# A change to a kernel

A Trainium2 kernel in raw Bass. Each change is traced through the code before it is run; then its result is given, and at the end why.

## The inputs

From the reference program:

~~~python
D_MODEL = 1024
BATCH = 1
SEQ = 1024
DEPTH = 1
DEC_BATCH = 8
DEC_SEQ = 8
PAST_LEN = 8192
PAGE_SIZE = 128
RET_HEADS = 8
RET_DK = 64
RET_DV = D_MODEL // RET_HEADS
RET_CHUNK = 128
ROPE_BASE = 10000.0
LRU_WIDTH = D_MODEL
LRU_BLOCKS = 16
LRU_BW = LRU_WIDTH // LRU_BLOCKS
CONV_W = 4
LRU_C = 8.0
PEER_HEADS = 8
PEER_NKEYS = 128
PEER_N = PEER_NKEYS * PEER_NKEYS
PEER_DKEY = 256
PEER_HALF = PEER_DKEY // 2
PEER_TOPK = 16
PEER_BLOCK = 128
Q_W = RET_HEADS * RET_DK
V_W = RET_HEADS * RET_DV
IN_WIDTH = 2 * Q_W + 2 * V_W + 2 * LRU_WIDTH + 2 * D_MODEL
EPS = 1e-6
kernel_name = "hybrid_retention_rglru_peer_adaln_step"
F32 = jnp.float32
_drawn_inputs = setup_inputs
def setup_inputs(seed: int = 0) -> dict:
    key = jax.random.key(seed)
    ks = jax.random.split(key, 32)
    nrm = lambda k, shape, s: jax.random.normal(k, shape, F32) * s
    gain = lambda k, shape: 1.0 + 0.05 * jax.random.normal(k, shape, F32)
    a0 = jax.random.uniform(ks[17], (DEPTH, LRU_WIDTH), F32, minval=0.9, maxval=0.999)
    return {
        "x_prompt": nrm(ks[0], (BATCH, SEQ, D_MODEL), 1.0),
        "x_sample": nrm(ks[1], (DEC_BATCH, DEC_SEQ, D_MODEL), 1.0),
        "c_prompt": nrm(ks[2], (BATCH, D_MODEL), 1.0),
        "c_sample": nrm(ks[3], (DEC_BATCH, D_MODEL), 1.0),
        "state_ret": nrm(ks[4], (DEPTH, DEC_BATCH, RET_HEADS, RET_DK, RET_DV), 0.5),
        "state_lru": nrm(ks[5], (DEPTH, DEC_BATCH, LRU_WIDTH), 0.5),
        "state_conv": nrm(ks[6], (DEPTH, DEC_BATCH, CONV_W - 1, LRU_WIDTH), 1.0),
        "w_ada": nrm(ks[7], (DEPTH, D_MODEL, 6 * D_MODEL), 0.5 * D_MODEL ** -0.5),
        "b_ada": nrm(ks[8], (DEPTH, 6 * D_MODEL), 0.01),
        "norm1_w": gain(ks[9], (DEPTH, D_MODEL)),
        "w_in": nrm(ks[10], (DEPTH, D_MODEL, IN_WIDTH), D_MODEL ** -0.5),
        "ret_gn_w": gain(ks[11], (DEPTH, V_W)),
        "conv_w": nrm(ks[12], (DEPTH, CONV_W, LRU_WIDTH), CONV_W ** -0.5),
        "conv_b": nrm(ks[13], (DEPTH, LRU_WIDTH), 0.01),
        "lru_wa": nrm(ks[14], (DEPTH, LRU_BLOCKS, LRU_BW, LRU_BW), LRU_BW ** -0.5),
        "lru_ba": nrm(ks[15], (DEPTH, LRU_WIDTH), 0.01),
        "lru_wx": nrm(ks[16], (DEPTH, LRU_BLOCKS, LRU_BW, LRU_BW), LRU_BW ** -0.5),
        "lru_bx": nrm(ks[18], (DEPTH, LRU_WIDTH), 0.01),
        "lru_lambda": jnp.log(a0) - jnp.log1p(-a0),
        "w_out": nrm(ks[19], (DEPTH, D_MODEL, D_MODEL), D_MODEL ** -0.5),
        "norm2_w": gain(ks[20], (DEPTH, D_MODEL)),
        "peer_wq": nrm(ks[21], (DEPTH, D_MODEL, PEER_HEADS * PEER_DKEY), D_MODEL ** -0.5),
        "peer_k1": nrm(ks[22], (DEPTH, PEER_NKEYS, PEER_HALF), PEER_HALF ** -0.5),
        "peer_k2": nrm(ks[23], (DEPTH, PEER_NKEYS, PEER_HALF), PEER_HALF ** -0.5),
        "peer_u": nrm(ks[24], (DEPTH, PEER_N, D_MODEL), D_MODEL ** -0.5),
        "peer_v": nrm(ks[25], (DEPTH, PEER_N, D_MODEL), 1.0),
        "final_norm_w": gain(ks[26], (D_MODEL,)),
    }
def setup_inputs(seed=0):
    import zlib
    import numpy as np
    out = dict(_drawn_inputs(seed))
    spreads = {}
    factors = {'ret_gn_w': 3.738, 'lru_ba': 24.815, 'lru_bx': 8.0}
    for name, (base, spread) in spreads.items():
        noise = np.random.default_rng([zlib.crc32(name.encode()), seed]).standard_normal(out[name].shape)
        drawn = base * np.exp(spread * noise) if base else spread * noise
        out[name] = __import__('jax').numpy.asarray(drawn.astype(out[name].dtype))
    for name, factor in factors.items():
        out[name] = (out[name] * factor).astype(out[name].dtype)
    return out
~~~

## The kernel

This version passes the check below. Parts that the changes do not touch are left out, as marked.

~~~python
import math
from contextlib import ExitStack
import numpy as np
import concourse.bass as bass
from concourse import mybir
F32 = mybir.dt.float32
U32 = mybir.dt.uint32
BF16 = mybir.dt.bfloat16
ALU = mybir.AluOpType
ACT = mybir.ActivationFunctionType
AX = mybir.AxisListType.X
P = 128
D = 1024
KC = D // P
SEQ = 1024
NB, NS = 8, 8
TS = NB * NS
# ... lines 18 to 20 left out
H = 8
DK = 64
CONV = 4
HIST = CONV - 1
# ... lines 25 to 29 left out
NKEY = 128
# ... lines 31 to 33 left out
BANK = 512
STAIRS = ((0, 1, 16, 0), (1, 1, 8, 16), (2, 2, 5, 24), (4, 4, 3, 34), (8, 8, 1, 46))
NCAND = 54
ADA_W = 512
ADA_CH = ADA_W // P
NSLAB = 6 * D // ADA_W
EARLY = (2, 3, 0, 1)
# ... lines 41 to 44 left out
GT = 2 * P
NGRP = SEQ // GT
SG = 0
XG = ((0, GT + TS), (GT + TS, GT), (2 * GT + TS, GT), (3 * GT + TS, GT))
PW = 2 * NKEY
HK = NKEY // 2
VB, SB, VD = 4, 4, 6
QB = P // SB
NSU = H // 2
# ... lines 54 to 56 left out
TKU = 17
NU = SEQ + TS
FIRST_Q, LAST_Q = -2, 4 * NGRP - 3
SLOTS = 14
# ... lines 61 to 70 stand in the diff
def steps(row):
    _, n0, n1, m0, m1, count = row
    pieces = (m1 - m0) * NPIECE
    for j in range(count):
        yield (range(m0 * NPIECE + pieces * j // count, m0 * NPIECE + pieces * (j + 1) // count),
               range(n0 + (n1 - n0) * j // count, n0 + (n1 - n0) * (j + 1) // count))
def placed():
    done, read = [], []
    for row in stages():
# ... lines 80 to 86 left out
def tables():
# ... lines 88 to 90 left out
    half = DK // 2
# ... lines 92 to 105 left out
    scale = DK ** -0.5
# ... lines 107 to 122 left out
        self.sample = sample
        self.base = 0 if sample else H
# ... lines 125 to 136 left out
class Chain:
    def __init__(self, eng, sem):
        self.eng, self.sem, self.base, self.k, self.off = eng, sem, 0, 0, None
    def __call__(self, ins):
        self.k += 1
        ins.then_inc(self.sem, 1)
        at = self.base + self.k
# ... lines 144 to 149 left out
        self.base, self.k, self.off = self.base + n * self.per, 0, None
    def flat(self):
        self.base, self.k = self.base + self.k, 0
def program(nc, I, O, S):
    ctx = ExitStack()
    def sem(name):
        return ctx.enter_context(nc.semaphore(name))
    def sb(c, name, shape, dt=F32):
        return c.enter_context(nc.sbuf_tensor(name, shape, dt))
# ... lines 159 to 170 left out
    with ctx:
        vacc = ctx.enter_context(nc.psum_tensor("vacc", [P, KC, GT], F32))
        scat = [ctx.enter_context(nc.psum_tensor(f"scat{i}", [P, 512], F32)) for i in range(2)]
        tps = ctx.enter_context(nc.psum_tensor("tps", [P, 512], F32))
        nps = ctx.enter_context(nc.psum_tensor("nps", [P, 512], F32))
        vflat = vacc[:, :, :].rearrange("p k t -> p (k t)")
# ... lines 177 to 181 left out
        W = sb(ctx, "W", [P, NKEY, GT])
        flat = W[:, :, :].rearrange("p e t -> p (e t)")
        def carve(home, lo, shape):
            n = math.prod(shape[1:])
            ap = home[0:shape[0], lo:lo + n]
            names = "abcd"[:len(shape) - 1]
            if len(names) == 1:
                return ap
            return ap.rearrange(f"p ({' '.join(names)}) -> p {' '.join(names)}", **dict(zip(names[1:], shape[2:])))
        bump, top = [0], [NKEY * GT]
        def early_tile(shape):
            lo, n = bump[0], math.prod(shape[1:])
            bump[0] += n
            assert bump[0] <= top[0]
            return carve(flat, lo, shape)
        fnw = sb(ctx, "fnw", [P, KC])
        g1T, sh2T, gain2, g2T = (sb(ctx, n, [P, KC, 1 + NB]) for n in ("g1T", "sh2T", "gain2", "g2T"))
        ones = sb(ctx, "ones", [P, P])
        ident = sb(ctx, "ident", [P, P])
# ... lines 201 to 204 left out
        htok = sb(ctx, "htok", [P, 2, D])
# ... lines 206 to 216 left out
        oh2 = sb(ctx, "oh2", [P, 2, SB, NKEY], BF16)
        oh1 = sb(ctx, "oh1", [P, 2, SB // 2, HK, 2], BF16)
        oh1w = sb(ctx, "oh1w", [P, 2, 3, SB // 2, HK, 2], BF16)
# ... lines 220 to 226 left out
        dots = [sb(ctx, f"dots{u}", [P, P]) for u in range(3)]
# ... lines 228 to 234 left out
        wo = flat[:, bump[0]:bump[0] + KC * D].rearrange("p (k n) -> p k n", n=D)
# ... lines 236 to 239 left out
        bump[0] = KC * LATER + KC * D
        after_wo = bump[0]
        bump[0] = NKEY * GT - 3520
        top_wo = bump[0]
# ... lines 244 to 259 left out
        h0, c0 = carve(scr_, 576, [P, KC, NB]), carve(scr_, 640, [P, KC, NB * HIST])
        S0, Sout = carve(htok_, 0, [DK, NB, P]), carve(htok_, 1024, [DK, NB, P])
        w_in_sems = [sem(f"w_in{j}") for j in range(6)]
        wab_in, wo_in, wab_clear = sem("wab_in"), sem("wo_in"), sem("wab_clear")
        S0_in, S0_used, x_in, small_in = sem("S0_in"), sem("S0_used"), [sem("x_in0"), sem("x_in1")], sem("small_in")
# ... lines 265 to 281 left out
        zA, zB = Half(True), Half(False)
        bump[0] = after_wo
        ada = [early_tile([P, KC, ADA_W]) for u in range(len(EARLY) - 1)] + [ada_late]
        row = [early_tile([1 + NB, ADA_W]) for u in range(2)]
# ... lines 286 to 294 left out
        with nc.Block() as block:
# ... lines 296 to 357 left out
            def _(pe):
# ... lines 359 to 377 left out
                def turn(i):
                    u = i % 2
                    pe.wait_ge(row_ready, i + 1)
                    if i >= 2:
                        pe.wait_ge(mod_read, i - 1)
                    hold(pe)
                    for m in range(ADA_CH):
                        mm = pe.transpose(pk[:, u * 512 + m * 9:u * 512 + (m + 1) * 9], row[u][:, m * P:(m + 1) * P], ident[0:1 + NB, 0:1 + NB])
                    mm.then_inc(row_turned, 1)
# ... lines 387 to 438 left out
        def half_tiles(z):
# ... lines 440 to 457 left out
            else:
                assert bump[0] <= top_wo - 2 * NKEY
                z.rt = carve(flat, wo_rest, [P, nt, 2, DK])
                z.xr = carve(scr_, 0, [P, HIST + z.n])
                z.th, z.om, z.dsq = carve(x3_, 0, [P, n]), carve(x3_, n, [P, n]), carve(sqb_, 0, [P, n])
# ... lines 463 to 469 stand in the diff
        st_ready, st_free, var_free = sem("st_ready"), sem("st_free"), sem("var_free")
        qkv_ready, xr_ready, xr_used = sem("qkv_ready"), sem("xr_ready"), sem("xr_used")
        rope_ready, glru_ready, gret_ready, ga_ready, ga_used, gb_ready = (sem(n) for n in ("rope_ready", "glru_ready", "gret_ready", "ga_ready", "ga_used", "gb_ready"))
        xl_ready, r_ready, i_ready, th_ready, a_ready, m2_ready, mult_ready = (sem(n) for n in ("xl_ready", "r_ready", "i_ready", "th_ready", "a_ready", "m2_ready", "mult_ready"))
        qkT_ready, pT_ready, kz_ready, S_ready, Sout_ready, o_ready, d_ready, dsq_ready, sdv_ready = (sem(n) for n in ("qkT_ready", "pT_ready", "kz_ready", "S_ready", "Sout_ready", "o_ready", "d_ready", "dsq_ready", "sdv_ready"))
        mg_ready, mg_out, st_out, lo_out, f_done, slab_row = (sem(n) for n in ("mg_ready", "mg_out", "st_out", "lo_out", "f_done", "slab_row"))
        def mix_sync(sp, z, f, last):
# ... lines 477 to 497 left out
                    carry_load(sp, f + 1)
# ... lines 499 to 504 stand in the diff
        def carry_load(sp, f):
            sp.dma_start(zB.Sall[:, 0, :], S["st"][bass.ds(f, 1)].rearrange("o k v -> k (o v)")).then_inc(S0_in, 16)
# ... lines 507 to 903 left out
        with nc.Block() as block:
# ... lines 905 to 923 left out
            def _(pe):
                qkv_high(pe, zA, 0)
                qkv_low(pe, zA, 0)
# ... lines 927 to 932 stand in the diff
                v.sem_inc(f_done, 1)
                v.sem_inc(st_out, 32)
                v.sem_inc(mg_out, 16)
# ... lines 936 to 949 left out
                v.tensor_copy(sh2T[:, :, :], modT[:, SH2:SH2 + KC, :])
                v.tensor_copy(g2T[:, :, :], modT[:, G2:G2 + KC, :])
                v.tensor_copy(fnw[:, :], vec[:, V_FN, :])
# ... lines 953 to 977 stand in the diff
        h_in, v_in = [sem("h_in0"), sem("h_in1")], [sem(f"v_in{i}") for i in range(VB)]
        used, v_used, gelu_ready, tr4_ready, picks_ready, oh_ready, sc_ps, w_evac, vacc_ready, ev_ready = (sem("s4_" + n) for n in (
# ... lines 980 to 994 left out
        def scored(m):
            return m if m < H else H + m - NGRP * H if m >= NGRP * H else m + NSU
        def x2_end(g):
# ... lines 998 to 1014 stand in the diff
                    sp.dma_start(wq[j % 4][:, :, :].rearrange("p k n -> p (k n)"), I["wq"][j % (2 * H)]).then_inc(wq_in[j % 4], 16)
# ... lines 1016 to 1022 stand in the diff
                    sp.dma_start(htok[:, t % 2, :], S["hn2"][t]).then_inc(h_in[t % 2], 16)
# ... lines 1024 to 1028 left out
                def x3_load(g):
                    c0 = XG[g][0]
                    sp.dma_start(x3[:, :, :], S["x2"][:, :, c0:c0 + GT].rearrange("k p t -> p k t")).then_inc(x2g_in, 16)
# ... lines 1032 to 1038 stand in the diff
                x2_store(0)
                for j in range(6):
# ... lines 1041 to 1052 left out
                mix_sync(sp, zB, H - 1, True)
                sp.dma_start(O["conv"], convo[:, :, :]).then_inc(lo_out, 16)
# ... lines 1055 to 1075 stand in the diff
                sp.wait_ge(x2_out, 16 * NGRP)
                x3_load(0)
# ... lines 1078 to 1103 left out
            def _(g):
# ... lines 1105 to 1113 left out
                def reload(m):
# ... lines 1115 to 1117 left out
                    at = scored(m) - H
# ... lines 1119 to 1123 left out
                def product_at(m, x):
                    G, h, _ = unit(m)
                    at = min(done[m] + 3, (done + [NU])[m + 1] + 1) if x else done[m] + 1
# ... lines 1127 to 1140 left out
                for n in range(NU, NU + TS):
                    gather(n, I["peer_v"], NT - 1, n - NU)
            @block.vector
# ... lines 1144 to 1155 stand in the diff
                        dl_(v.tensor_tensor(tmp2.rearrange("p k (b t) -> p k b t", t=NS), scat[0][:, :].rearrange("p (k b t) -> p k b t", k=KC, t=NS),
# ... lines 1157 to 1163 stand in the diff
                        v.scalar_tensor_tensor(o[:, k, 0:GT], x[:, k, 0:GT], gain2[:, k, 0:1], rstd2[:, 0:GT], ALU.mult, ALU.mult).then_inc(scaled2, 1)
                    if g == SG:
                        shp = [P, KC, NB, NS]
                        t4, o4 = tmp2.rearrange("p k (b t) -> p k b t", t=NS), o[:, :, GT:].rearrange("p k (b t) -> p k b t", t=NS)
                        dl_(v.tensor_tensor(tmp2, x[:, :, GT:], bc(rstd2[:, GT:], 1, [P, KC, TS]), ALU.mult))
                        dl_(v.tensor_tensor(t4, t4, bc(gain2[:, :, 1:1 + NB], 3, shp), ALU.mult))
                        v.tensor_tensor(o4, t4, bc(sh2T[:, :, 1:1 + NB], 3, shp), ALU.add).then_inc(scaled2, 1)
# ... lines 1171 to 1195 left out
                def piece(x):
                    m, p = divmod(x, NPIECE)
                    G, h, nt = unit(m)
                    at = m * TKU
                    src = sc0[:, h, :] if G == 0 else scr[:, m % 2, :]
                    src = src.rearrange("p (t u n) -> p t u n", u=2, n=NKEY)
# ... lines 1202 to 1275 left out
                def vrow(n):
# ... lines 1277 to 1281 left out
                    v.scalar_tensor_tensor(acc[:, :], rows[:, s, :], dots[(NT - 1) % 3][:, c:c + 1], acc[:, :], ALU.mult, ALU.add).then_inc(used, 1)
                def tile_weights(t, n):
# ... lines 1284 to 1291 stand in the diff
                    dl_(v.tensor_scalar(n[1], e, NKEY - 1, None, ALU.bitwise_and))
# ... lines 1293 to 1298 stand in the diff
                    v.tensor_copy(e2s[:, us], tps[:, 2 * P:3 * P])
                    dl_(v.tensor_copy(d[:, :], tps[:, 0:P]))
                    for j in range(3):
# ... lines 1302 to 1304 left out
                        if j < 2:
                            dl_(ins)
# ... lines 1307 to 1317 stand in the diff
                        v.tensor_tensor(oh1[:, h, :, :, :], bc(iota4[:, half * HK:(half + 1) * HK, :], 1, shp),
                                        bc(e1s[:, k].rearrange("p (a n) -> p a n", n=2), 2, shp), ALU.is_equal).then_inc(eq_ready, 1)
                        v.wait_ge(eq_ready, b + 1)
                        shp = [P, 3, SB // 2, HK, 2]
                        v.tensor_tensor(oh1w[:, h, :, :, :, :], bc(oh1[:, h, :, :, :], 1, shp), bc(wpart[:, u * QB + j, :, :, :], 3, shp), ALU.mult).then_inc(oh_ready, 1)
                        for x in pieces:
                            piece(x)
                        for n in cols:
                            if n < NU:
                                dot(n)
                            else:
                                vrow(n)
# ... lines 1330 to 1342 left out
                def mixed_step(at):
                    for x in at[0]:
                        piece(x)
                    for n in at[1]:
                        dot(n)
                plan = stages()
# ... lines 1349 to 1361 left out
                for half in range(2):
                    if half:
                        ids(H - 1)
# ... lines 1365 to 1382 stand in the diff
                    if i >= 0 and q == 3:
# ... lines 1384 to 1413 left out
            @block.scalar
# ... lines 1415 to 1430 stand in the diff
                        act.wait_ge(s_ps, scored(8 * g + h - 1) + 1)
                    ins = act.activation(qh[u][:, :], scat[u][:, 0:GT], ACT.Copy)
# ... lines 1433 to 1435 left out
                def scores(m):
# ... lines 1437 to 1441 left out
                    at, n = scored(m) - H, nt * PW
# ... lines 1443 to 1445 left out
                    act.activation(scst[at % 2][:, 0:n], tps[:, lo:lo + n], ACT.Copy).then_inc(s_ready, 1)
                    act.wait_ge(s_ready, scored(m) + 1)
                    act.dma_start(S["sc"][spilled(m)][:, 0:n], scst[at % 2][:, 0:n]).then_inc(sp_out[at % 2], 16)
# ... lines 1449 to 1459 stand in the diff
                    act.wait_ge(tr_ready, 2 * SG + 3)
                    act.activation(stg[0][0:TS, :], vflat[0:TS, 0:D], ACT.Copy).then_inc(tr_free, 1)
                    act.wait_ge(tr_free, 2 * SG + 3)
# ... lines 1463 to 1472 left out
                def hot2(b0, u, i, q):
                    b, h = b0 + i * VB + q, q % 2
                    act.wait_ge(sc_ps, b + 1)
                    act.wait_ge(oh2_ready, b + 1)
                    for n in range(SB):
                        k = i * (VB * SB) + (u * P + q * SB + n)
                        ins = act.activation(dist[:, n, :], iota[:, :], ACT.Abs, bias=e2s[:, bass.ds(k, 1)], scale=-1.0)
# ... lines 1480 to 1489 stand in the diff
                    g, q4 = divmod(i, 4)
                    tile = u if i < 0 else 2 * g + u + (2 if q4 > 1 else 0)
                    act.wait_ge(picks_ready, tile + 1)
                    hold(act)
                    n = QB // VB
                    for q in range(2):
                        hot2(b0, u, 0, q)
                    for lo, hi in ((0, n // 2), (n // 2, n - 1)):
                        with act.Fori(lo, hi) as k:
                            for q in range(VB):
                                evacuate(b0, u, half, k, q)
                                hot2(b0, u, k, q + 2)
                        if lo == 0 and between is not None:
                            between()
                    for q in range(VB):
                        evacuate(b0, u, half, n - 1, q)
                        if q < 2:
                            hot2(b0, u, n - 1, q + 2)
                def squares(g, p):
# ... lines 1509 to 1511 left out
                    act.activation(sqb[:, :, :], x3[:, 4 * p:4 * p + 4, :], ACT.Square).then_inc(sq4_ready, 1)
# ... lines 1513 to 1530 stand in the diff
                act.wait_ge(x2_out, 16)
                act.wait_ge(hn_out[0], HN_OUT[8])
                for u in range(2):
# ... lines 1534 to 1550 stand in the diff
                        expo(g + 1)
                    quarter(4 * g, (lambda: squares(g - 1, 0)) if g else None)
# ... lines 1553 to 1571 left out
            @block.tensor
# ... lines 1573 to 1596 stand in the diff
                    pe.wait_ge(wq_in[j % 4], 16 * (j // 4 + 1))
                    if j >= 2:
                        pe.wait_ge(qh_ready, j - 1)
                    if g == SG:
# ... lines 1601 to 1607 stand in the diff
                    pe.wait_ge(s_ready, scored(m))
# ... lines 1609 to 1615 left out
                    else:
                        for u in range(2):
                            lo = (h % 2) * PW + u * NKEY
# ... lines 1619 to 1627 stand in the diff
                    hold(pe)
# ... lines 1629 to 1631 left out
                def turn(t):
                    pe.wait_ge(ef_ready, t + 1)
                    if t:
                        pe.wait_ge(picks_ready, t)
                    hold(pe)
# ... lines 1637 to 1650 stand in the diff
                    def block_steps(i, clear):
                        for s in range(VB):
                            pe.wait_ge(v_in[s], g * (16 * NKEY // VB) + i * 16 + (q4 * (16 * QB // VB) + 16))
                            e1 = slice(s, s + 1) if clear else bass.ds(i * VB + (q4 * QB + s), 1)
                            for k in range(KC):
                                if clear and s == 0 and g and k % 2 == 0:
                                    pe.wait_ge(ev_ready, 4 * g + k // 2 - 3)
                                mm = pe.matmul(vacc[:, k, :], vbuf[:, s, k * P:(k + 1) * P], W[:, e1, :].rearrange("p o t -> p (o t)"),
                                               start=(clear and s == 0 and k % 2 == 0), stop=False, skip_group_check=True)
                            mm.then_inc(v_used, 1)
                            if scattering:
                                batch(batch0(i4) + i * VB + s, s)
                    lo = 0
                    if q4 == 0:
                        block_steps(0, True)
                        lo = 1
# ... lines 1667 to 1694 stand in the diff
                pe.wait_ge(tr_free, 2 * SG + 3)
                pe.wait_ge(qh_ready, 16)
                qkv_high(pe, zB, 0)
                qkv_low(pe, zB, 0)
# ... lines 1699 to 1711 stand in the diff
                    pe.wait_ge(w_evac, batch0(4 * g) + 2)
                    quarter(4 * g, True)
# ... lines 1714 to 1744 left out
SCRATCH = {"mga": (KC, P, TA), "mgb": (KC, P, LATER), "st": (H, DK, P), "x2": (KC, P, T), "hn2": (NT, P, D), "sc": (NUNIT - H, P, 2 * PW)}
def kernel(**inputs):
# ... lines 1747 to 1755 left out
    cuts = [w[:, i * 64:(i + 1) * 64] for i in range(16)]
# ... lines 1757 to 1774 left out
    I = {k: nc.dram_tensor(f"in_{k}", v.shape, F32, kind="ExternalInput").ap() for k, v in arrays.items()}
    O = {k: nc.dram_tensor(f"out_{k}", s, F32, kind="ExternalOutput").ap() for k, s in OUTS.items()}
    S = {k: nc.dram_tensor(f"scratch_{k}", s, F32, kind="Internal").ap() for k, s in SCRATCH.items()}
# ... lines 1778 to 1785 left out
~~~

## The check

Each version is built for the chip and then run in the instruction-level simulator with its race detector on. The run must end, and the outputs must be finite and agree with the reference within bounds. A version can fail by a data race, a semaphore race, a deadlock, NaN or inf, wrong values, a read of memory that it has not written, or a refusal by the build. The simulator fills memory that was never written with NaN and refuses most reads of bytes that still belong to an earlier tile.

## Change 1, to the kernel above

~~~diff
--- before.py
+++ after.py
@@ -61,10 +61,10 @@
 ORDER = (0, 1, 8, 2, 3, 4, 5, 6, 7)
 def stages():
     rows = [("p", 0, 0, 0, 4, 4), ("y", 0, 12, 4, 5, 12), ("m", 12, 112, 5, 8, SLOTS * H // 2),
-            ("n", 112, 236, 8, 8, SLOTS * H // 2), ("z", 236, 2 * P, 8, 8, 20), ("r", 2 * P, 2 * P, 8, 11, 24),
-            ("s", 2 * P, 284, 11, 14, 28), ("t", 284, 316, 14, 16, 32)]
-    cuts = [316, 316, 340, 400] + [400 + (1024 - 400) * (i + 1) // 10 for i in range(10)] + [NU, NU + 64, NU + 64]
-    units = [16, 17, 18, 20, 22, 24, 26, 28, 30, 32, 33, 34, 35, 36, 36, 36, 36]
+            ("n", 112, 216, 8, 8, SLOTS * H // 2), ("z", 216, 2 * P, 8, 8, 2 * KC), ("r", 2 * P, 2 * P, 8, 10, 16),
+            ("s", 2 * P, 2 * P, 10, 11, 8)]
+    cuts = [2 * P, 284, 312] + [3 * P + 64 * i for i in range(11)] + [NU, NU + 64, NU + 64]
+    units = [11, 13, 16, 17, 19, 21, 23, 25, 27, 29, 31, 33, 34, 36, 36, 36, 36]
     for n, i in enumerate(range(FIRST_Q, LAST_Q + 1)):
         rows.append((i, cuts[n], cuts[n + 1], units[n], units[n + 1], QB))
     return rows
@@ -463,7 +463,48 @@
         def seqs(ap, w):
             return ap.rearrange("p (b t) -> p b t", t=w)
         half_tiles(zA)
+        assert bump[0] <= after_wo + 9 * D
         half_tiles(zB)
+        def at_wo(lo, shape):
+            return carve(flat, after_wo + lo, shape)
+        tmp2, qs = at_wo(0, [P, KC, TS]), at_wo(KC * TS, [P, 2, NSU, 2, TS])
+        wq = [at_wo(2 * D + n * D, [P, KC, P]) for n in range(4)]
+        qh = [at_wo(8 * D + n * GT, [P, GT]) for n in range(2)]
+        rstd2 = at_wo(8 * D + 2 * GT, [P, GT + TS])
+        XW = KC * (GT + TS)
+        hn0, x0 = at_wo(9 * D, [P, KC, GT + TS]), at_wo(9 * D + XW, [P, KC, GT + TS])
+        hn2T = [hn0, carve(flat, KC * GT, [P, KC, GT]), hn0, carve(flat, top_wo, [P, KC, GT])]
+        x2T = [x0, carve(flat, 0, [P, KC, GT]), x0, at_wo(6 * D, [P, KC, GT])]
+        keys = carve(flat, top_wo - 2 * NKEY, [P, 2, NKEY])
+        assert 9 * D + 2 * XW + after_wo <= top_wo - 2 * NKEY
+        mg_in = [sem(f"mg_in{i}") for i in range(2)]
+        o2_ready = sem("o2_ready")
+        def x_load(sp, g):
+            c0, n = XG[g]
+            sp.dma_start(x2T[g][:, :, 0:n], I["xT"][:, c0:c0 + n].rearrange("(k p) t -> p k t", p=P)).then_inc(x_in[g % 2], 16)
+        def mg_load(sp, g, heads):
+            n = XG[g][1]
+            src = S["mga"] if g == 0 else S["mgb"][:, :, (g - 1) * GT:g * GT]
+            sp.dma_start(hn2T[g][:, 0:heads, 0:n], src[0:heads].rearrange("f p t -> p f t")).then_inc(mg_in[g % 2], 16)
+        def mixed_low(pe, z, g):
+            pe.wait_ge(wo_in, 16 * g + 16)
+            pe.wait_ge(mg_in[g], 16)
+            pe.wait_ge(pj_free, 5 * (z.base + H) + 1)
+            pe.wait_ge(pk_free, 4 * (z.base + H) + 1)
+            for k in range(KC - 1):
+                for m in range(KC):
+                    pe.matmul(vacc[:, m, :], wo[:, k, m * P:(m + 1) * P], hn2T[g][:, k, 0:GT], start=(k == 0 and m % 2 == 0), stop=False, skip_group_check=True)
+        def mixed_high(pe, z, g):
+            pe.wait_ge(mg_ready, z.base + H)
+            for m in range(KC):
+                pe.matmul(vacc[:, m, :], wo[:, KC - 1, m * P:(m + 1) * P], z.osb[:, 0:GT], start=False, stop=True, skip_group_check=True).then_inc(o2_ready, 1)
+            if g == SG:
+                pe.wait_ge(var_free, z.base + H + 1)
+                for m in range(KC):
+                    for k in range(KC):
+                        src = hn2T[g][:, k, GT:] if k < KC - 1 else z.osb[:, GT:]
+                        mm = pe.matmul(scat[0][:, m * TS:(m + 1) * TS], wo[:, k, m * P:(m + 1) * P], src, start=(k == 0), stop=(k == KC - 1))
+                mm.then_inc(o2_ready, 1)
         pj_ready, pk_ready, pj_free, pk_free = sem("pj_ready"), sem("pk_ready"), sem("pj_free"), sem("pk_free")
         w_used = [sem(f"w_used{j}") for j in range(6)]
         wab_used = sem("wab_used")
@@ -499,6 +540,10 @@
             else:
                 sp.wait_ge(w_used[5], f + (b + 1))
                 sp.wait_ge(wab_used, f + (b + 1))
+                g = 0 if z.sample else 1
+                sp.wait_ge(mg_out, 16 * (b + H))
+                mg_load(sp, g, H - 1)
+                x_load(sp, g)
                 sp.dma_start(wo, I["w_out"].rearrange("(k p) n -> p k n", p=P)).then_inc(wo_in, 16)
             sp.wait_ge(mg_ready, f + (b + 1))
             sp.dma_start(S["mga" if z.sample else "mgb"][bass.ds(f, 1)].rearrange("o p t -> p (o t)"), z.osb[:, :]).then_inc(mg_out, 16)
@@ -927,6 +972,8 @@
                 with pe.Fori(0, H - 1) as f:
                     mix_tensor(pe, zA, f, False)
                 mix_tensor(pe, zA, H - 1, True)
+                mixed_low(pe, zA, 0)
+                mixed_high(pe, zA, 0)
             @block.vector
             def _(v):
                 v.sem_inc(xr_used, 1)
@@ -953,25 +1000,16 @@
                 v.scalar_tensor_tensor(gain2[:, :, :], modT[:, SC2:SC2 + KC, :], 1.0, bc(vec[:, V_N2, :], 2, [P, KC, 1 + NB]), ALU.add, ALU.mult)
         for ch in (al_, gl_):
             ch.flat()
-        bump[0] = after_wo
-        wq = [early_tile([P, KC, P]) for n in range(4)]
-        x2T = [early_tile([P, KC, GT + TS]), carve(flat, 0, [P, KC, GT])]
-        hn2T = [early_tile([P, KC, GT + TS]), carve(flat, KC * GT, [P, KC, GT])]
-        rstd2, tmp2 = early_tile([P, GT + TS]), early_tile([P, KC, TS])
-        qh = [early_tile([P, GT]) for n in range(2)]
-        qs = early_tile([P, 2, NSU, 2, TS])
-        bump[0] = top_wo - 2 * NKEY
-        keys = early_tile([P, 2, NKEY])
         sc0 = vbuf[:, :, :].rearrange("p s (h n) -> p (s h) n", n=2 * PW)
         scst = [carve(sqb_, u * 2 * PW, [P, 2 * PW]) for u in range(2)]
         stg = [carve(x3_, u * D, [P, D]) for u in range(2)]
         xs, ps = (htok[:, 0, q * 512:(q + 1) * 512].rearrange("p (k t) -> p k t", t=TS) for q in range(2))
         acc = htok[:, 1, :]
         done, read = placed()
-        mg_in, wq_in = [sem(f"mg_in{i}") for i in range(2)], [sem(f"wq_in{i}") for i in range(4)]
+        wq_in = [sem(f"wq_in{i}") for i in range(4)]
         hn_out, sp_out, sc_in = [sem(f"hn_out{i}") for i in range(2)], [sem(f"sp_out{i}") for i in range(2)], [sem(f"sc_in{i}") for i in range(2)]
         x2_out = sem("x2_out")
-        o2_ready, x2_ready, sq_ready2, ssum2, sd2, hn2_ready = (sem(n) for n in ("o2_ready", "x2_ready", "sq_ready2", "ssum2", "sd2", "hn2_ready"))
+        x2_ready, sq_ready2, ssum2, sd2, hn2_ready = (sem(n) for n in ("x2_ready", "sq_ready2", "ssum2", "sd2", "hn2_ready"))
         scaled2, q_ps, qh_ready, s_ps, s_ready, tr_ready, tr_free = (sem(n) for n in ("scaled2", "q_ps", "qh_ready", "s_ps", "s_ready", "tr_ready", "tr_free"))
         tk, dk, pos_ready, hot_ready, idx_ready, max_ready, exp_ready = (sem(n) for n in ("tk", "dk", "pos_ready", "hot_ready", "idx_ready", "max_ready", "exp_ready"))
         landed = [sem(f"landed{i}") for i in range(VD)]
@@ -998,17 +1036,15 @@
             return 8 * (g + 1) + (1 if g >= SG else 0)
         def x2_begin(g):
             return 8 * g + (1 if g > SG else 0)
+        def turn_bank(g, t):
+            return vflat[:, 0:D] if g > 1 else vflat[:, t * D:(t + 1) * D]
+        first_scat = [vflat[:, (2 + h) * BANK:(2 + h) * BANK + SB * HK] for h in range(2)]
         def turns(g, t):
             return 2 * g + t + (1 if g > SG else 0)
         HN_OUT = {2: 48, 3: 16, 4: 64, 5: 32, 6: 80, 7: 48, 8: 32}
         with nc.Block() as block:
             @block.sync
             def _(sp):
-                def x_load(g):
-                    c0, n = XG[g]
-                    src = S["mga"] if g == 0 else S["mgb"][:, :, (g - 1) * GT:g * GT]
-                    sp.dma_start(hn2T[g % 2][:, :, 0:n], src.rearrange("f p t -> p f t")).then_inc(mg_in[g % 2], 16)
-                    sp.dma_start(x2T[g % 2][:, :, 0:n], I["xT"][:, c0:c0 + n].rearrange("(k p) t -> p k t", p=P)).then_inc(x_in[g % 2], 16)
                 def wq_load(j):
                     if j >= 4:
                         sp.wait_ge(q_ps, j - 3)
@@ -1016,7 +1052,7 @@
                 def x2_store(g):
                     c0, n = XG[g]
                     sp.wait_ge(x2_ready, x2_end(g))
-                    sp.dma_start(S["x2"][:, :, c0:c0 + n].rearrange("k p t -> p k t"), x2T[g % 2][:, :, 0:n]).then_inc(x2_out, 16)
+                    sp.dma_start(S["x2"][:, :, c0:c0 + n].rearrange("k p t -> p k t"), x2T[g][:, :, 0:n]).then_inc(x2_out, 16)
                 def h_load(t):
                     sp.wait_ge(hn_out[t % 2], HN_OUT[t])
                     sp.wait_ge(used, (t - 1) * P)
@@ -1032,7 +1068,6 @@
                 def y_store(g):
                     sp.wait_ge(y_ready, g + 1)
                     sp.dma_start(O["y"][:, :, g * GT:(g + 1) * GT].rearrange("k p t -> p k t"), x3[:, :, :]).then_inc(y_out, 16)
-                x_load(0)
                 sp.dma_start(keys[:, :, :], I["keys"]).then_inc(small_in, 16)
                 for j in range(4):
                     wq_load(j)
@@ -1055,21 +1090,20 @@
                 sp.dma_start(O["lru"], lruo[:, :, :]).then_inc(lo_out, 16)
                 sp.wait_ge(st_out, 32 + 48 * H)
                 sp.wait_ge(mg_out, 16 + 32 * H)
-                x_load(1)
+                mg_load(sp, 2, H)
                 for j in range(16, 20):
                     wq_load(j)
-                x_load(2)
+                sp.wait_ge(o2_ready, x2_end(1))
+                x_load(sp, 2)
+                mg_load(sp, 3, H)
                 x2_store(1)
+                x_load(sp, 3)
+                x2_store(2)
+                x2_store(3)
                 for j in range(20, 36):
                     wq_load(j)
-                sp.wait_ge(x2_out, 32)
-                x_load(3)
-                x2_store(2)
                 h_load(2)
-                for j in range(36, 52):
-                    wq_load(j)
-                x2_store(3)
-                for j in range(52, 64):
+                for j in range(36, 64):
                     wq_load(j)
                 for u in range(2):
                     sp.wait_ge(hn_out[u], HN_OUT[6 + u])
@@ -1144,12 +1178,14 @@
             def _(v):
                 dl_(v.tensor_copy(iota4[:, :, :], bc(iota[:, :], 2, [P, NKEY, 2])))
                 v.sem_inc(sc_ps, 2)
-                def residual(g):
-                    x = x2T[g % 2]
+                def residual(g, between=None):
+                    x = x2T[g]
                     v.wait_ge(x_in[g % 2], 16 * (g // 2 + 2))
                     for m in range(KC):
                         v.wait_ge(o2_ready, x2_begin(g) + 2 * (m // 2) + 2)
                         v.scalar_tensor_tensor(x[:, m, 0:GT], vacc[:, m, :], g1T[:, m, 0:1], x[:, m, 0:GT], ALU.mult, ALU.add).then_inc(x2_ready, 1)
+                        if between is not None:
+                            between()
                     if g == SG:
                         shp = [P, KC, NB, NS]
                         v.wait_ge(o2_ready, x2_end(g))
@@ -1157,7 +1193,7 @@
                                             bc(g1T[:, :, 1:1 + NB], 3, shp), ALU.mult))
                         v.tensor_tensor(x[:, :, GT:], x[:, :, GT:], tmp2, ALU.add).then_inc(x2_ready, 1)
                 def scale(g):
-                    x, o, n = x2T[g % 2], hn2T[g % 2], XG[g][1]
+                    x, o, n = x2T[g], hn2T[g], XG[g][1]
                     v.wait_ge(sd2, g + 1)
                     dl_(v.reciprocal(rstd2[:, 0:n], rstd2[:, 0:n]))
                     for k in range(KC):
@@ -1284,8 +1320,8 @@
                     w = gw[:, (t // 2) % 2, t % 2, :, :].rearrange("p h k -> p (h k)")
                     v.wait_ge(gelu_ready, t + 1)
                     return v.tensor_tensor(dots[t % 3][:, 0:n], dots[t % 3][:, 0:n], w[:, 0:n], ALU.mult)
-                def tile_picks(t):
-                    u, d = t % 2, dots[t % 3]
+                def picks_low(t):
+                    u = t % 2
                     e = eidx[:, (t // 2) % 2, u, :]
                     n = [ef[:, w, :].bitcast(U32) for w in range(2)]
                     v.tensor_scalar(n[0], e, 7, None, ALU.logical_shift_right)
@@ -1293,6 +1329,8 @@
                     for w in range(2):
                         v.tensor_copy(ef[:, w, :], n[w])
                     tile_weights(t, P).then_inc(ef_ready, 1)
+                def picks_high(t):
+                    u, d = t % 2, dots[t % 3]
                     v.wait_ge(tr4_ready, t + 1)
                     us = slice(u * P, (u + 1) * P)
                     v.tensor_copy(e1s[:, us], tps[:, P:2 * P])
@@ -1307,11 +1345,16 @@
                             dl_(v.tensor_tensor(d4, d4, part, ALU.subtract))
                     ins.then_inc(picks_ready, 1)
                     v.wait_ge(picks_ready, t + 1)
+                def tile_picks(t):
+                    picks_low(t)
+                    picks_high(t)
                 def quarter(row):
                     i = row[0]
                     u, half = quarter_place(i)
                     for j, (pieces, cols) in enumerate(steps(row)):
                         b, h = batch0(i) + j, j % 2
+                        if b == 6 * SB:
+                            scale(3)
                         k = slice(u * P + j * SB, u * P + (j + 1) * SB)
                         v.wait_ge(sc_ps, b + 1)
                         shp = [P, SB // 2, HK, 2]
@@ -1365,18 +1408,23 @@
                     slots = steps(plan[2 + half])
                     for f in range(half * H // 2, (half + 1) * H // 2):
                         mix_vector(v, zB, f, lambda: mixed_step(next(slots)))
-                for g in range(1, NGRP + 1):
-                    for at in steps(plan[3 + g]):
-                        mixed_step(at)
-                    if g < NGRP:
-                        residual(g)
-                        scale(g)
+                residual(1)
                 v.wait_ge(lo_out, 32)
-                v.wait_ge(max_ready, 2)
                 soft_high(0)
-                tile_picks(0)
-                tile_picks(1)
-                for row in plan[8:]:
+                picks_low(0)
+                slots = steps(plan[4])
+                residual(2, lambda: mixed_step(next(slots)))
+                picks_high(0)
+                scale(1)
+                residual(3, lambda: mixed_step(next(slots)))
+                picks_low(1)
+                picks_high(1)
+                for at in steps(plan[5]):
+                    mixed_step(at)
+                scale(2)
+                for at in steps(plan[6]):
+                    mixed_step(at)
+                for row in plan[7:]:
                     i = row[0]
                     g, q = divmod(i, 4)
                     quarter(row)
@@ -1415,16 +1463,19 @@
             def _(act):
                 act.sem_inc(w_evac, 2)
                 act.sem_inc(oh2_ready, 1)
-                def spread(g):
+                def squares2(g):
                     act.wait_ge(x2_ready, x2_end(g))
                     n = XG[g][1]
                     for q in range(2):
-                        act.activation(hn2T[g % 2][:, 4 * q:4 * q + 4, 0:n], x2T[g % 2][:, 4 * q:4 * q + 4, 0:n], ACT.Square).then_inc(sq_ready2, 1)
+                        act.activation(hn2T[g][:, 4 * q:4 * q + 4, 0:n], x2T[g][:, 4 * q:4 * q + 4, 0:n], ACT.Square).then_inc(sq_ready2, 1)
+                def root2(g):
                     act.wait_ge(ssum2, g + 1)
+                    n = XG[g][1]
                     act.activation(rstd2[:, 0:n], nps[:, 0:n], ACT.Sqrt, bias=epsb[:, 0:1], scale=1.0 / D).then_inc(sd2, 1)
+                def shift2(g):
                     for k in range(KC):
                         act.wait_ge(scaled2, x2_begin(g) + k + 1)
-                        act.activation(hn2T[g % 2][:, k, 0:GT], hn2T[g % 2][:, k, 0:GT], ACT.Identity, bias=sh2T[:, k, 0:1]).then_inc(hn2_ready, 1)
+                        act.activation(hn2T[g][:, k, 0:GT], hn2T[g][:, k, 0:GT], ACT.Identity, bias=sh2T[:, k, 0:1]).then_inc(hn2_ready, 1)
                 def query(g, h, u):
                     act.wait_ge(q_ps, 16 * g + 2 * h + u + 1)
                     if h or g:
@@ -1449,11 +1500,11 @@
                 def turned(g, t):
                     act.wait_ge(tr_ready, turns(g, t) + 1)
                     if g == 0:
-                        act.activation(htok[:, t, :], vflat[:, t * D:(t + 1) * D], ACT.Copy).then_inc(tr_free, 1)
+                        act.activation(htok[:, t, :], turn_bank(g, t), ACT.Copy).then_inc(tr_free, 1)
                         return
                     if HN_OUT[2 * g + t] > 16:
                         act.wait_ge(hn_out[t], HN_OUT[2 * g + t] - 16)
-                    act.activation(stg[t][:, :], vflat[:, t * D:(t + 1) * D], ACT.Copy).then_inc(tr_free, 1)
+                    act.activation(stg[t][:, :], turn_bank(g, t), ACT.Copy).then_inc(tr_free, 1)
                     act.wait_ge(tr_free, turns(g, t) + 1)
                     act.dma_start(S["hn2"][2 * g + t], stg[t][:, :]).then_inc(hn_out[t], 16)
                 def turned_sample():
@@ -1480,10 +1531,10 @@
                     ins.then_inc(abs_ready, 1)
                     act.wait_ge(abs_ready, b + 1)
                     act.activation(oh2[:, h, :, :], dist[:, :, :], ACT.Relu, bias=ones[:, 0:1], scale=-1.0).then_inc(oh2_ready, 1)
-                def evacuate(b0, u, half, i, q):
+                def evacuate(b0, u, half, i, q, banks=scat):
                     act.wait_ge(sc_ps, b0 + i * VB + (q + 3))
                     act.activation(W[:, half * HK:(half + 1) * HK, bass.ds(i * (VB * SB) + (u * P + q * SB), SB)],
-                                   scat[q % 2][:, 0:SB * HK].rearrange("p (t e) -> p e t", t=SB), ACT.Copy).then_inc(w_evac, 1)
+                                   banks[q % 2][:, 0:SB * HK].rearrange("p (t e) -> p e t", t=SB), ACT.Copy).then_inc(w_evac, 1)
                 def quarter(i, between=None):
                     u, half = quarter_place(i)
                     b0 = batch0(i)
@@ -1513,18 +1564,42 @@
                 def root(g):
                     act.wait_ge(sums_ready, 2 * g + 2)
                     act.activation(rs4[:, :], nps[:, 0:GT], ACT.Sqrt, bias=epsb[:, 0:1], scale=1.0 / D).then_inc(rs_ready, 1)
-                def cross(g):
-                    spread(g)
+                def cross(g, between):
                     for h in range(H):
                         query(g, h, 0)
+                        between(2 * h)
                         if h:
                             scores(8 * g + h - 1)
                         query(g, h, 1)
-                        if h == 1:
+                        between(2 * h + 1)
+                        if h == 2:
                             turned(g, 0)
+                        if h == (2 if g == 1 else 3):
                             turned(g, 1)
                     scores(8 * g + 7)
-                cross(0)
+                def later(x):
+                    if x == 3:
+                        squares2(3)
+                    elif x == 11:
+                        root2(2)
+                    elif x == 14:
+                        shift2(2)
+                def first_hot2(b):
+                    act.wait_ge(picks_ready, b // QB + 1)
+                    hot2(0, 0, 0, b)
+                def scattered(x):
+                    if x == 10:
+                        root2(3)
+                    for b in (2 * x, 2 * x + 1):
+                        evacuate(0, 0, 0, 0, b, first_scat)
+                        if b + 2 < 2 * QB:
+                            first_hot2(b + 2)
+                    if x == 14:
+                        shift2(3)
+                squares2(0)
+                root2(0)
+                shift2(0)
+                cross(0, lambda x: None)
                 turned_sample()
                 for m in range(NGRP * H, NUNIT):
                     scores(m)
@@ -1534,17 +1609,22 @@
                     act.wait_ge(sp_out[u], 16 * (NSU // 2))
                 with act.Fori(0, H) as f:
                     mix_scalar(act, zB, f)
-                for g in range(1, NGRP):
-                    cross(g)
                 expo(0)
                 gelu(0)
+                squares2(1)
+                root2(1)
+                squares2(2)
+                shift2(1)
                 gelu(1)
+                cross(1, later)
+                first_hot2(0)
+                first_hot2(1)
                 act.wait_ge(x2_out, 16 * NGRP)
+                cross(2, scattered)
+                cross(3, lambda x: scattered(16 + x))
                 for u in range(2):
                     act.wait_ge(hn_out[u], HN_OUT[6 + u])
                     act.wait_ge(sp_out[u], 16 * ((NUNIT - H) // 2))
-                quarter(-2)
-                quarter(-1)
                 for g in range(NGRP):
                     last = g == NGRP - 1
                     if not last:
@@ -1573,24 +1653,17 @@
             def _(pe):
                 pe.sem_inc(v_used, VB)
                 def mixed(g):
-                    pe.wait_ge(wo_in, 16 if g == 0 else 32)
-                    pe.wait_ge(mg_in[g % 2], 16 * (g // 2 + 1))
-                    if g:
-                        pe.wait_ge(tr_free, turns(g, 0))
+                    pe.wait_ge(mg_in[g % 2], 32)
                     for m in range(KC):
+                        pe.wait_ge(x2_ready, x2_begin(g - 1) + 2 * (m // 2) + 2)
                         for k in range(KC):
-                            mm = pe.matmul(vacc[:, m, :], wo[:, k, m * P:(m + 1) * P], hn2T[g % 2][:, k, 0:GT], start=(k == 0), stop=(k == KC - 1))
-                        mm.then_inc(o2_ready, 1)
-                    if g == SG:
-                        for m in range(KC):
-                            for k in range(KC):
-                                mm = pe.matmul(scat[0][:, m * TS:(m + 1) * TS], wo[:, k, m * P:(m + 1) * P], hn2T[g % 2][:, k, GT:], start=(k == 0), stop=(k == KC - 1))
+                            mm = pe.matmul(vacc[:, m, :], wo[:, k, m * P:(m + 1) * P], hn2T[g][:, k, 0:GT], start=(k == 0), stop=(k == KC - 1))
                         mm.then_inc(o2_ready, 1)
                 def sum_squares(g):
                     n = XG[g][1]
                     for k in range(KC):
                         pe.wait_ge(sq_ready2, 2 * g + k // 4 + 1)
-                        mm = pe.matmul(nps[:, 0:n], ones[:, :], hn2T[g % 2][:, k, 0:n], start=(k == 0), stop=(k == KC - 1))
+                        mm = pe.matmul(nps[:, 0:n], ones[:, :], hn2T[g][:, k, 0:n], start=(k == 0), stop=(k == KC - 1))
                     mm.then_inc(ssum2, 1)
                 def query(g, h, u):
                     j, n = 16 * g + 2 * h + u, XG[g][1]
@@ -1601,7 +1674,7 @@
                         pe.wait_ge(scaled2, x2_end(g))
                     for k in range(KC):
                         pe.wait_ge(hn2_ready, 8 * g + k + 1)
-                        mm = pe.matmul(scat[u][:, 0:n], wq[j % 4][:, k, :], hn2T[g % 2][:, k, 0:n], start=(k == 0), stop=(k == KC - 1))
+                        mm = pe.matmul(scat[u][:, 0:n], wq[j % 4][:, k, :], hn2T[g][:, k, 0:n], start=(k == 0), stop=(k == KC - 1))
                     mm.then_inc(q_ps, 1)
                 def scores(m):
                     G, h, nt = unit(m)
@@ -1619,9 +1692,13 @@
                             mm = pe.matmul(tps[:, lo:lo + NKEY], qs[:, u, h, :, :].rearrange("p w t -> p (w t)"), keys[:, u, :], start=True, stop=True)
                     mm.then_inc(s_ps, 1)
                 def turned(g, t):
+                    if g == 1:
+                        pe.wait_ge(x2_ready, x2_end(3))
+                    elif g:
+                        pe.wait_ge(tr_free, turns(g, t))
                     hold(pe)
                     for j in range(KC):
-                        mm = pe.transpose(vflat[:, t * D + j * P:t * D + (j + 1) * P], hn2T[g % 2][:, j, t * P:(t + 1) * P], ident[:, :])
+                        mm = pe.transpose(turn_bank(g, t)[:, j * P:(j + 1) * P], hn2T[g][:, j, t * P:(t + 1) * P], ident[:, :])
                     mm.then_inc(tr_ready, 1)
                 def turned_sample():
                     pe.wait_ge(tr_free, 2 * SG + 2)
@@ -1637,14 +1714,14 @@
                     for w, src in enumerate((dots[t % 3][:, :], ef[:, 0, :], ef[:, 1, :])):
                         mm = pe.transpose(tps[:, w * P:(w + 1) * P], src, ident[:, :])
                     mm.then_inc(tr4_ready, 1)
-                def batch(b, q):
+                def batch(b, q, banks=scat):
                     h = q % 2
                     pe.wait_ge(oh_ready, b + 1)
                     pe.wait_ge(oh2_ready, b + 2)
                     pe.wait_ge(w_evac, b + 1)
                     for n in range(SB):
                         for j in range(3):
-                            mm = pe.matmul(scat[h][:, n * HK:(n + 1) * HK], oh2[:, h, n, :], oh1w[:, h, j, n // 2, :, n % 2], start=(j == 0), stop=(j == 2), skip_group_check=True)
+                            mm = pe.matmul(banks[h][:, n * HK:(n + 1) * HK], oh2[:, h, n, :], oh1w[:, h, j, n // 2, :, n % 2], start=(j == 0), stop=(j == 2), skip_group_check=True)
                     mm.then_inc(sc_ps, 1)
                 def quarter(i4, scattering):
                     g, q4 = divmod(i4, 4)
@@ -1667,28 +1744,37 @@
                     hold(pe)
                     with pe.Fori(lo, QB // VB) as i:
                         block_steps(i, False)
-                def scatter(b0):
-                    with pe.Fori(0, QB // VB) as i:
-                        for s in range(VB):
-                            batch(i * VB + (b0 + s), s)
                 def sums(g, p):
                     pe.wait_ge(sq4_ready, 2 * g + p + 1)
                     for k in range(KC // 2):
                         mm = pe.matmul(nps[:, 0:GT], ones[:, :], sqb[:, k, :], start=(p == 0 and k == 0), stop=(p == 1 and k == KC // 2 - 1), skip_group_check=True)
                     mm.then_inc(sums_ready, 1)
-                def cross(g):
-                    mixed(g)
-                    sum_squares(g)
+                def cross(g, between):
                     for h in range(H):
                         query(g, h, 0)
+                        between(2 * h)
                         if h:
                             scores(8 * g + h - 1)
                         query(g, h, 1)
-                        if h == 1:
+                        between(2 * h + 1)
+                        if h == 2:
                             turned(g, 0)
+                        if h == (2 if g == 1 else 3):
                             turned(g, 1)
                     scores(8 * g + 7)
-                cross(0)
+                def later(x):
+                    if x == 1:
+                        turn(1)
+                        pe.wait_ge(picks_ready, 2)
+                    elif x == 9:
+                        sum_squares(2)
+                def scattered(x):
+                    for b in (2 * x, 2 * x + 1):
+                        batch(b, b, first_scat)
+                    if x == 9:
+                        sum_squares(3)
+                sum_squares(0)
+                cross(0, lambda x: None)
                 turned_sample()
                 for m in range(NGRP * H, NUNIT):
                     scores(m)
@@ -1699,13 +1785,16 @@
                 with pe.Fori(0, H - 1) as f:
                     mix_tensor(pe, zB, f, False)
                 mix_tensor(pe, zB, H - 1, True)
-                for g in range(1, NGRP):
-                    cross(g)
+                mixed_low(pe, zB, 1)
+                mixed_high(pe, zB, 1)
+                mixed(2)
+                turn(0)
+                sum_squares(1)
+                mixed(3)
+                cross(1, later)
+                cross(2, scattered)
+                cross(3, lambda x: scattered(16 + x))
                 pe.wait_ge(s_ready, NUNIT)
-                turn(0)
-                turn(1)
-                scatter(0)
-                scatter(QB)
                 pe.wait_ge(tr_free, NT)
                 for g in range(NGRP):
                     last = g == NGRP - 1
~~~

### Trace

1. Hunks in order.
 - `stages`: drops one row, new `cuts` and `units`.
 - After `half_tiles`: `at_wo` tiles `tmp2`, `qs`, `wq`, `qh`, `rstd2`, four `hn2T`/`x2T`, `keys`; new `mg_load`, `mixed_low`, `mixed_high`.
 - `mix_sync`: at the last f, wait `mg_out`, load mg and x.
 - PE of block 2: mixed 0 moved there.
 - `turn_bank`, `first_scat`: `vacc` banks 0-1 and 2-3.
 - SP: loads and stores reordered.
 - Vector: `residual(between)`, picks split, `scale(3)` inside a quarter, waits on `max_ready` dropped.
 - Scalar and PE: `spread` split; `cross` takes `between`; batches 0..63 run inside `cross(2)` and `cross(3)`.

2. Row table. Seven named rows (p, y, m, n, z, r, s) are indices 0..6, so `plan[2+half]`, `plan[4]`, `plan[5]`, `plan[6]`, `plan[7:]` match. Row z has 2*KC = 16 steps; two residuals call `between` 8 times each, so the generator is used up exactly. `cuts` has 3+11+3 = 17 entries, `units` 17, and the quarters -2..13 are 16 rows.
 Do columns come after their units? i=-2: columns 256..284 need heads 0-1, units 8, 9, done in row r. i=-1: 284..312 need units to 11, done in i=-2. i=0: 312..384 needs to 15, done in i=-1. i=4: 576..640 with units 23→25; column 624 needs unit 23, which ends at step 16 of 32, while 624 falls at step 24. i=8: 832..896, units 31→33, likewise. The table is consistent.

3. Space, in words of `flat`. `wo` ends at `after_wo` = 8*LATER + 8192; with LATER = 3*GT (the three groups that `mgb` is sliced for) this is 14336. `wq` is 16384..20480, `x2T[3]` 20480..22528, `qh` and `rstd2` 22528..23360, `hn0` 23552..26112, `x0` 26112..28672, `keys` 28992..29248, `hn2T[3]` 29248..31296 of 32768. No two of these overlap. Could `hn0` hit zA's live tiles? `assert bump[0] <= after_wo + 9 * D` bounds them at 23552. The places of `zB.osb` and `modT` are left out.

4. Loads at the last f. `mg_out` has a 16 seed, then 16 per f: seven stores give 128 = 16*(0+8) for zA, and 16+128+112 = 256 = 16*(8+8) for zB. `mg_load` takes 7 heads; the eighth comes from `z.osb` after `mg_ready` 8 or 16, the value SP itself waits on. `mg_in[0]` reaches 16 then 32; `mixed` waits 32. `x_in` waits 32 and 48 fit one load each.

5. Does `mixed_low` accumulate properly? Pairs m share a bank. At k=0 the even m has `start`, clearing the bank's bits; the odd m then overwrites on clear bits. Later k adds. The Trainium skill's PSUM page gives exactly this idiom as valid for disjoint columns. `mixed_high` adds with no `start`. `o2_ready` gets 8+1 for g=0 and 8 for g=1: `x2_end(1)` = 17, as waited. Residual waits `2*(m//2)+2`, so both halves of a bank are finished before Vector reads it. `mixed(2)` waits `x2_ready` 9+2*(m//2)+2, so a bank is rewritten only after both reads.

6. SP reloads. `mg_load(2)` and `wq` 16..19 go out after `mg_out` 272, while `mixed_high(zB)` may still read `zB.osb`. `x_load(2)` and `mg_load(3)` wait `o2_ready` 17. A clash needs `osb` in 16384..20480 or `hn0`; the deciding line is left out, so it stays a risk. `x_load(3)` follows `x2_store(1)`, whose wait is `x2_ready` 17. Hence `x2_store(3)` waits 33 after its load was issued, so SP has no cycle.

7. Engine order between the residuals. PE: `mixed(2)`, `turn(0)`, `sum_squares(1)`, `mixed(3)`, `cross(1)`. Vector: `residual(1)`, `picks_low(0)`, `residual(2)`, `picks_high(0)`, `scale(1)`, `residual(3)`. `turn(0)` needs `ef_ready` 1, given before `residual(2)`. `scale(1)` needs `root2(1)`, hence `sum_squares(1)`, which needs only `squares2(1)`. Of Vector's work, `mixed(3)` needs residual 2 only. `gelu(1)` on Scalar needs row z finished in `residual(3)`, and PE supplies that ahead of `cross(1)`. No cycle.

8. `tps`: `turn(0)` writes it without the old `s_ready` wait. `ef_ready` comes after `gelu_ready`, which Scalar gives after all its mixing and older scores, and after Vector's mixing. `turn(1)` waits `picks_ready` 1, and `later(1)` then waits 2 before `scores(8)` at h=1. Both reads by Vector precede the rewrite.

9. `nps` and `rstd2`: `sum_squares(2)` at x=9 follows queries that waited `hn2_ready` from `shift2(1)`, after `root2(1)` read `nps`. `root2(2)` rewrites `rstd2` after `shift2(1)` saw all of `scale(1)`. The same holds for g=3: `sum_squares(3)` at x=9 of `cross(2)`, `root2(3)` at x=10.

10. Banks 2-3. `turned(1,1)` fills them; the `w_evac` 1 that `batch(0)` in `cross(2)` waits for is already seeded to 2. Can it overwrite before Scalar's copy? PE query j=32 waits `qh_ready` 31, which Scalar gives after its `turned(1,1)`, where it waited on `tr_free`. Ordered. `turned(2,0)` waits `tr_free` 5 and uses banks 0-1. At the end, `w_evac` 66 and `tr_free` 9 precede `quarter(0)`.

11. W writes. Batch b=0..63 with u=0 gives columns 4b..4b+3, half 0: words 0..16383. That covers `x2T[1]`, `hn2T[1]`, `wo`, `tmp2`, `qs`. Scalar waits `x2_out` 64, and `sc_ps` orders PE's earlier reads. `hn0`, `x0`, `wq`, `x2T[3]` lie higher.

12. Deadlock in the scatter. `evacuate` b waits `sc_ps` b+3, two seeds plus b+1 batches. `first_hot2(b+2)` waits b+3 as well. `scale(3)` at b=24 needs `sd2` 4, from x=10 after batches 18, 19. `shift2(3)` at x=14 follows; batches 24+ wait for Vector past `scale(3)`. `scale(2)` follows row r, whose units 8, 9 are scored by h=2 of `cross(1)`, before x=14 needs `scale(2)`. `turned(1,·)` waits x2 33, before row r. `h_load(2)` waits `q_ps` 32 through `wq_load(35)`; `cross(2)` has j=32..35 loaded. All progress.

13. The dropped `max_ready` wait sits before `soft_high(0)`, whose body is left out; Scalar's exponent must follow the maximum anyway. The riskiest visible access is the first batch into banks 2-3, closed by `pe.wait_ge(qh_ready, j - 1)`. No visible line fails; the open places are the hidden tile positions. The forecast is a pass, with a data race as the main alternative.

Verdict before the run: it passes the check (chance of passing: 69 in 100).

### Result

The version deadlocked.

~~~text
DeadlockException: Deadlock detected!
simulate(): machine quiescent with 8 timeline(s) still parked — deadlock:
  Core 0: ACT waits for DVE, DVE waits for PE, PE waits for ACT.
  The program has branches, so an instruction said to be still to come may never run.
  Core 0: ACT is stuck at I-20019 (Activation, kernel.py:1520): max_ready (Sem210) is 2 and must be >= 3. DVE I-13626 (TensorTensor, kernel.py:1224) would add 1, but comes 135 instructions after I-13445, where DVE is stuck; 2 more instructions would add to it.
  Core 0: DVE is stuck at I-13445 (TensorTensor, kernel.py:1361): s4_sc_ps (Sem230) is 194 and must be >= 195. PE I-28030 (Matmult, kernel.py:1724) would add 1, but comes 12 instructions after I-28018, where PE is stuck; 51 more instructions would add to it.
  Core 0: PE is stuck at I-28018 (EventSemaphore, just before kernel.py:1724): s4_oh2_ready (Sem242) is 193 and must be >= 194. ACT I-20029 (Activation, kernel.py:1533) would add 1, but comes 7 instructions after I-20019, where ACT is stuck; 119 more instructions would add to it.
  Core 0: PL is stuck at I-5638 (EventSemaphore, just before kernel.py:1147): s4_used (Sem224) is 580 and must be >= 581. DVE I-31498 (ISA, kernel.py:1311) would add 1, but comes 6 instructions after I-13445, where DVE is stuck; 571 more instructions would add to it.
  Core 0: SP is stuck at I-30167 (FusedRegOps, just before kernel.py:1064): s4_v_used (Sem225) is 133 and must be >= 134. PE I-28039 (Matmult, kernel.py:1735) 
~~~

## Trying a fix

ACT waits for `max_ready` 3 with 2 present, likely in `expo(2)`, which stands before its `quarter(4)`. That quarter starts at batch 192 (six quarters of QB = 32). PE needs `oh2_ready` 194 for batch 192, which ACT would give behind that wait. DVE at batch 194 needs `sc_ps` 195, and its missing maximum is 135 instructions ahead. The maximum of group 2 likely needs unit 23. The new `units` start row 4 at 23, so unit 23 ends at that row's step 16; the old list had 26. Row 8 repeats the slip: it starts at 31, though `expo(3)` likely needs unit 31. A repair needs 24 units before row 4 and 32 before row 8. Moving `expo` could break hidden orders; `units` is the line at fault. The SP line is cut.

~~~diff
--- before.py
+++ after.py
@@ -65,5 +65,5 @@
             ("s", 2 * P, 2 * P, 10, 11, 8)]
     cuts = [2 * P, 284, 312] + [3 * P + 64 * i for i in range(11)] + [NU, NU + 64, NU + 64]
-    units = [11, 13, 16, 17, 19, 21, 23, 25, 27, 29, 31, 33, 34, 36, 36, 36, 36]
+    units = [11, 13, 16, 18, 20, 22, 24, 26, 28, 30, 32, 33, 34, 36, 36, 36, 36]
     for n, i in enumerate(range(FIRST_Q, LAST_Q + 1)):
         rows.append((i, cuts[n], cuts[n + 1], units[n], units[n + 1], QB))
~~~

Rows 0 to 7 now hold two units each, so groups 2 and 3 end with rows 3 and 7, as group 1 ends with row -1, which the run passed. The list keeps 17 entries and from row 0 never runs ahead of the old one, so the `gw` and `eidx` halves should be free; unit 24 follows column 511 and unit 32 follows column 767. The risks are hidden reload timing and later faults in rows 4 to 13. A pass is expected. Chance of passing: 82 in 100.

The patched version passed the check.

The run confirms that the patched table lets the program end with right values; it was not run on a chip. The patch cures the fault and keeps the change's shorter lead-in and its scatter inside `cross`. Entries 3 to 10 of `units` each rise by one; of these, only entries 6 and 10 are bound by the exponentials. The try's 24 units before row 4 and 32 before row 8 are enough but slightly more than needed: the message shows that Vector finished the steps of batches 192 and 193 while Scalar waited, so the last unit could also end in the first two steps of its row. No run showed the fault at row 8 alone. The readings of `expo` rest on its left-out body.

## Why change 1 failed

The deciding rule is that all 8 * (g + 2) units of groups 0 to g + 1 are done before Vector comes to its third step in row 4g, where it waits for a batch that needs Scalar; ending them before the row is enough. The reason is that Scalar calls `expo(g + 1)` ahead of `quarter(4 * g, ...)`. Before the change, `units` had 18, 26 and 33 at rows 0, 4 and 8, against 16, 24 and 32. On a chip the same waits would hang: the Trainium skill's page on debugging hangs names unsatisfiable semaphore waits as a cause.

The trace in hindsight. Step 2 went wrong. It tested the table only against columns: "i=4: 576..640 with units 23→25; column 624 needs unit 23, which ends at step 16 of 32", and closed with "The table is consistent". It thus found that unit 23 is finished inside row 4, but tested no other consumer of a unit.

Scalar's `expo(g + 1)`, printed directly above `quarter(4 * g, ...)`, asks for more than the columns do. The entries at rows 0, 4 and 8 are 16, 23 and 31 in the failing version and 16, 24 and 32 in the patched version. Step 2 likewise passed i=8, "units 31→33", where the same shortfall stands.

Step 12's "All progress" does not trace the loop over g that follows the scatter. Step 13 considered `max_ready` only at `soft_high(0)`, and its "No visible line fails" was false: the failing `units` line and the call `expo(g + 1)` are both printed.

To carry over. When a change re-deals work among scheduled rows, list every consumer of each item, those on other engines included, and check that each item is finished before its producer waits for work that stands behind that consumer in its engine's order. Here it is enough that all eight units of group g + 1 end before row 4g.
